# A change to a kernel

A Trainium2 kernel in raw Bass. Each change is traced through the code before it is run; then its result is given, and at the end why.

## The inputs

From the reference program:

~~~python
D_MODEL = 1024
BATCH = 1
SEQ = 256
DEPTH = 1
A_HEADS = 8
A_HEAD_DIM = 128
IDX_HEADS = 8
IDX_DIM = 64
TOPK_MAX = 256
Q_BLOCK = 128
REL_BUCKETS = 32
REL_MAX_DIST = 128
B_HEADS = 8
B_HEAD_DIM = D_MODEL // B_HEADS
B_CHUNK = 64
C_HEADS = 4
C_QK_DIM = 256
C_V_DIM = 512
C_CHUNK = 128
N_GROUPS = 4
EXPERTS_PER_GROUP = 8
N_EXPERTS = N_GROUPS * EXPERTS_PER_GROUP
EXPERT_TOPK = 2
D_EXPERT = 512
EPS = 1e-6
A_WIDTH = A_HEADS * A_HEAD_DIM
B_WIDTH = B_HEADS * B_HEAD_DIM
C_QK_WIDTH = C_HEADS * C_QK_DIM
C_V_WIDTH = C_HEADS * C_V_DIM
IN_SPLITS = (A_WIDTH, A_WIDTH, A_WIDTH, IDX_HEADS * IDX_DIM, IDX_DIM, IDX_HEADS,
             B_WIDTH, B_WIDTH, B_WIDTH, B_WIDTH,
             C_QK_WIDTH, C_QK_WIDTH, C_V_WIDTH, C_V_WIDTH,
             D_MODEL, D_MODEL, D_MODEL)
N_IN = sum(IN_SPLITS)
DEPTH_2 = 2
N_A = DEPTH_2 // 2
N_B = DEPTH_2 - N_A
D_FF = ((8 * D_MODEL // 3 + 127) // 128) * 128
FFN_RES_SCALE = 0.5
D_A = 2 * D_MODEL
CHUNK = 128
SGU_GROUPS = 8
def setup_inputs(seed=0):
    out = dict(first_inputs(seed))
    for name, value in second_inputs(seed + 1).items():
        if name != "x":
            out[name + "_2"] = value
    return out
def setup_inputs(seed=0):
    import zlib
    import numpy as np
    out = dict(_drawn_inputs(seed))
    spreads = {}
    factors = {'norm2_g': 2.765,
     'hgrn_norm_g': 4.145,
     'router_group_b': 64.0,
     'router_expert_b': 8.0,
     'ffn_norm_2': 3.866,
     'mix_norm_2': 3.916,
     'a_ln_g_2': 33.074,
     'a_ln_b_2': 32.238,
     'a_b_s_2': 4.81,
     'kv_norm_2': 20.349,
     'final_norm_2': 8.328}
    for name, (base, spread) in spreads.items():
        noise = np.random.default_rng([zlib.crc32(name.encode()), seed]).standard_normal(out[name].shape)
        drawn = base * np.exp(spread * noise) if base else spread * noise
        out[name] = jnp.asarray(drawn.astype(out[name].dtype))
    for name, factor in factors.items():
        out[name] = (out[name] * factor).astype(out[name].dtype)
    return out
~~~

## The kernel

This version passes the check below. Parts that the changes do not touch are left out, as marked.

~~~python
from contextlib import ExitStack
import numpy as np
import concourse.bass as bass
from concourse import mybir
F32 = mybir.dt.float32
F32R = mybir.dt.float32r
U32 = mybir.dt.uint32
I32 = mybir.dt.int32
ALU = mybir.AluOpType
ACT = mybir.ActivationFunctionType
AX = mybir.AxisListType.X
NR = 5
# ... lines 13 to 16 left out
BIG = 1e30
# ... lines 18 to 22 left out
C_ID, C_ONE, C_J, C_SU, C_SL, C_UI, C_IOTA, C_CM = range(0, 1024, 128)
C_LV = 1024
# ... lines 25 to 38 left out
class Waits:
    def __init__(self, e, at, dry):
        self.e, self.at, self.dry, self.past = e, at, dry, {}
    def wait_ge(self, *key):
        if key not in self.at:
            assert self.dry, key
            return
        s, v = self.at[key]
        if self.past.get(id(s), 0) < v:
            self.past[id(s)] = v
# ... lines 49 to 55 stand in the diff
        for b in list(self.gens):
            for _ in range(b[1]):
                if next(b[0], "end") == "end":
                    self.gens.remove(b)
                    break
    def join(self):
        while self.gens:
            if next(self.gens[0][0], "end") == "end":
                self.gens.pop(0)
# ... lines 65 to 67 left out
        self.succ, self.final, self.raw, self.after = None, None, None, None
        if prev:
            prev.succ = self
class Piece:
    def __init__(self, seq, load, view, n, ada=None, **info):
        self.seq, self.load, self.view, self.n, self.ada = seq, load, view, n, ada
        self.j = len(seq)
        self.g, self.k, self.m, self.b = [info.get(q) for q in "gkmb"]
        self.end, self.name, self.kind = info.get("end", False), info.get("name"), info.get("kind")
        self.width = info.get("width", 512)
        self.after = None
        load.final = self
        seq.append(self)
# ... lines 81 to 90 left out
def build(nc, a, out, scr):
    with ExitStack() as ctx:
        base = (nc.sbuf_base + 31) // 32 * 32
        placed = [0]
        def mem(off, n):
            placed[0] += 1
            return nc.alloc_sbuf_tensor_at(f"m{placed[0]}", [128, n], F32, offset=base + 4 * off)[:, :]
        def hl(offh, offl, n):
            return rv(v256(mem(offh, n))), rv(v256(mem(offl, n)))
        bank = [ctx.enter_context(nc.psum_tensor(f"bank{i}", [128, 512], F32)) for i in range(8)]
        signals, at, prefix = {}, {}, [""]
        def then_inc(ins, name, *keys, by=1):
            name = prefix[0] + name
            if name not in signals:
                signals[name] = Signal(ctx.enter_context(nc.semaphore(name)))
            s = signals[name]
            s.n += by
            for k in keys:
                at[k] = (s, s.n)
            ins.then_inc(s.sem, by)
# ... lines 111 to 114 left out
        VT = mem(22144, 128)
# ... lines 116 to 133 left out
        def K(c, n=128):
            return KC[:, c:c + n]
# ... lines 136 to 141 left out
        plan, G = [], {}
        tails, counts = {}, {}
        loads, XL, OL = [], {}, {}
        def load(dst, src, slot=None, release=None):
            if slot is None:
                kind, n = "raw", NR
                c = counts.get(kind, 0)
                counts[kind] = c + 1
                slot = (kind, c % n)
            ld = Load(len(loads), slot, tails.get(slot), dst, src, release)
            ld.raw = slots[slot]
            tails[slot] = ld
            loads.append(ld)
            return ld
        def plan_gemm1(name, W, kc, col0, ncols, width=512):
# ... lines 157 to 169 left out
        def plan_gemm2(name, W, kc, cols, evenodd=False):
# ... lines 171 to 189 left out
        def expert_src(e, s):
            W = a[("expert_w_gate", "expert_w_up", "expert_w_down")[s // 2]][0, e]
# ... lines 192 to 280 left out
        plan_gemm1("so", a["a_w_out_2"][0], 16, 0, 1024)
        plan_ffn(1)
        plan_ffn(2)
        wkv = a["w_kv_2"]
# ... lines 285 to 294 stand in the diff
            p.before = None
            if p.ada is None:
                p.slot = s % NH
                p.H, p.L = hs[p.slot][:, 0:p.n], ls[p.slot][:, 0:p.n]
# ... lines 299 to 303 left out
        def skey(p, what):
            return (what, p.j)
# ... lines 306 to 356 left out
        ST = rv(mem(26912, 2048)).rearrange("p (q n) -> p q n", q=NQ)
# ... lines 358 to 364 left out
        osg, ohg, oT = [[mem(39456 + 1024 * i + 512 * t, 512) for t in range(2)] for i in range(3)]
        oD, oG, of = mem(21504, 256), mem(21760, 64), osg[0]
# ... lines 367 to 369 left out
        class Norm:
            def __init__(self, name, gain, src, ready, oT=35360, row=None):
                self.name, self.gain, self.src, self.ready = name, gain, src, ready
                self.sq, self.ss, self.half = tiny(4), tiny(2), tiny(2)
                self.T = hl(oT, oT + 2048, 2048)
                self.row = row is not None and mem(row, 256)
        def gain_of(o):
            return lambda c: VT[:, o + c:o + c + 1]
        def halves(what, *head):
            return [[(what, *head, t, q) for t in range(2)] for q in range(2)]
        xt = [x[:, t, :] for t in range(2)]
# ... lines 381 to 387 stand in the diff
        kvT = hl(39456, 41504, 2048)
        fbuf = []
        for n in range(4):
            o = 24864 if n else 39456
            fbuf.append([rv(v256(mem(o + 512 * i, 512))) for i in range(4)] + [mem(o + 2048, 512), mem(o + 2560, 512)])
        zu, zv = mem(24864, 4096), mem(28960, 4096)
# ... lines 394 to 402 stand in the diff
            z_at[0] += n
# ... lines 404 to 419 left out
        def heads(head):
            gens, h = [], 0
            while h < 8 or gens:
                if h < 8 and len(gens) < 5:
                    gens.append(head(h))
                    h += 1
# ... lines 426 to 442 stand in the diff
            had = dict(w.past)
# ... lines 444 to 452 left out
        def tensor(e, w):
            ticks = Ticks()
            holder, turn = {}, {"m": 0, "s": 0}
            def take(which, *key):
                if which in turn:
                    i = 4 * (which == "s") + turn[which] % 4
                    turn[which] += 1
                else:
                    i = which
                if i in holder:
                    w.wait_ge("taken", holder[i])
                holder[i] = key
                where_is[key] = i
                return bank[i]
            def full(ins, *key):
                then_inc(ins, f"full{where_is[key]}", ("full", key))
            def used(ins, p, *keys):
                then_inc(ins, "used", skey(p, "used"),
                         *[("full", k) for k in keys])
            def three(o, s, m, first, last, skip=False):
                e.matmul(o, s[0], m[0], start=first, stop=False, skip_group_check=skip)
                e.matmul(o, s[0], m[1], start=False, stop=False, skip_group_check=skip)
                return e.matmul(o, s[1], m[0], start=False, stop=last, skip_group_check=skip)
# ... lines 476 to 483 stand in the diff
            def gemm1(name, X, ready, at=None):
                o = {}
                for p in walk(name):
                    if at and (p.g, p.k) in at:
                        enter(*at[p.g, p.k])
                    w.wait_ge(*skey(p, "L"))
                    for i in range(p.m):
                        k = p.k + i
                        w.wait_ge(*ready(k))
                        for t in range(2):
                            if k == 0:
                                o[t] = take("m", name, p.g, t)
                            rows = slice(128 * t, 128 * t + 128)
# ... lines 497 to 503 stand in the diff
                    if p.k == 0:
                        if kc > 8:
# ... lines 506 to 512 stand in the diff
                        w.wait_ge(*ready(k))
                        ins = three(o[p.b][:, c:c + 256], parts(p, 128 * i, 128), (X[0][:, k, :], X[1][:, k, :]),
                                    k == 0, k == kc - 1)
                    used(ins, p, *([(name, p.g, p.b) if kc > 8 else (name, p.g)] if p.end else []))
            def turn_pair(key, src, c, D=None):
                b = take("s", *key)
                for i in range(4):
# ... lines 520 to 523 left out
                    else:
                        w.wait_ge(("f2" if key[0] == "kv" else key[0]) + "D", i % 2)
# ... lines 526 to 532 left out
            def ada(g, q):
                for p in walk(("ada", g, q)):
# ... lines 535 to 545 left out
                    if g in (6, 7, 8, 9):
                        b = take("s", "adap", g)
                        half = 64 * (g % 2)
# ... lines 549 to 958 left out
            def enter(N, part):
                for t in range(2):
                    w.wait_ge(*N.ready[part][t])
                for cp in (2 * part, 2 * part + 1):
                    b = take("m", N.name, cp)
                    for i in range(4):
                        c = 2 * cp + i // 2
                        ins = e.transpose(b[:, 128 * i:128 * i + 128], N.src[i % 2][:, 128 * c:128 * c + 128], K(C_ID))
                    full(ins, N.name, cp)
            def row(N):
                b = take("s", "row", N.name)
                for t in range(2):
                    w.wait_ge(N.name + "D", t)
                    ins = e.matmul(b[:, 128 * t:128 * t + 128], K(C_ONE), nD[:, 128 * t:128 * t + 128], start=True, stop=True)
                full(ins, "row", N.name)
# ... lines 974 to 1038 left out
            def mix():
                for _ in range(9):
                    yield
                for n in range(10):
# ... lines 1043 to 1050 left out
                        full(ins, "mix", n)
                    if n >= 2:
# ... lines 1053 to 1099 stand in the diff
            w.wait_ge("ident")
            b = take("m", "c")
            full(e.transpose(b[:, 0:8], vv2[0:8, :], K(C_ID)[0:8, 0:8]), "c")
# ... lines 1103 to 1108 left out
            w.wait_ge("rows", 0)
# ... lines 1110 to 1117 left out
            w.wait_ge("rows", 1)
# ... lines 1119 to 1127 left out
            for p in walk("ik"):
                w.wait_ge(*skey(p, "L"))
# ... lines 1130 to 1133 left out
            for p in walk("iw"):
                w.wait_ge(*skey(p, "L"))
                for t in range(2):
                    b = take("m", "iw", t)
                    rows = slice(128 * t, 128 * t + 128)
# ... lines 1139 to 1169 left out
            def m1_ready(k):
# ... lines 1171 to 1184 left out
            for p in walk("kk"):
                w.wait_ge(*skey(p, "L"))
                if p.g in (1, 2):
                    enter(nm[1], p.g - 1)
                b = take("m", "kk2", p.g)
                for k in range(8):
# ... lines 1191 to 1205 stand in the diff
            split = [0]
            def inc(ins, what, *keys):
                then_inc(ins, "act_" + what, *keys)
            def taken(ins, *key, also=()):
                then_inc(ins, f"bank{where_is[key]}_act", ("taken", key), *also)
            def got(*key):
                w.wait_ge("full", key)
                return bank[where_is[key]]
            def ahead(p):
                ahead_to(reach(p))
            def ahead_to(n):
                while split[0] < n:
                    q = plan[split[0]]
                    split[0] += 1
                    if q.ada is None:
                        w.wait_ge("ld", q.load.n)
                        if q.before:
                            w.wait_ge(*skey(q.before, "used"))
                        if q.after:
                            w.wait_ge(*q.after)
                        inc(e.activation(rv(fit(q.H, q.view.shape)), q.view, ACT.Copy), "h", skey(q, "H"))
            def walk(name):
# ... lines 1228 to 1235 stand in the diff
                    if p.end and ev:
                        ev(p)
            def copier(dst, ntot=None, scale=None, key=None):
# ... lines 1239 to 1263 left out
            def turned_high(name, T, cp, gain=None):
# ... lines 1265 to 1268 left out
                else:
                    for q in range(2):
                        inc(e.activation(T[0][:, 2 * cp + q, :], b[:, 256 * q:256 * q + 256], ACT.Copy,
                                         scale=gain(2 * cp + q)), "turn", (name + "H", cp))
# ... lines 1273 to 1488 left out
            def entered(N, part, keep=False):
                high(N, part, keep)
                for t in range(2):
                    square(N, t, part)
                if part:
                    mean_root(N)
# ... lines 1495 to 1537 left out
            def sgu_norm():
# ... lines 1539 to 1548 left out
                for _ in range(9):
                    yield
# ... lines 1551 to 1583 stand in the diff
                then_inc(e.dma_start(vv0[o:o + n, :], ap.rearrange("(r n) -> r n", n=128)), "rows_in0", ("rows", 0), by=16)
# ... lines 1585 to 1593 left out
            then_inc(e.dma_start(vv3[9:17, :], a["final_norm_g"].rearrange("(r n) -> r n", n=128)), "rows_in1", ("rows", 1),
# ... lines 1595 to 1614 left out
            first = [p.j for p in G["first"]]
# ... lines 1616 to 1740 left out
            ffn(1, nf[2])
            ffn(2, keep=True)
            for p in walk("kk"):
# ... lines 1744 to 1764 stand in the diff
            then_inc(e.dma_start(out[0, 128:256, :], x[:, 1, :]), "out1", ("out_done", 1), by=16)
        acc_free = {7: ("full", ("ada", 6)), 9: ("full", ("ada", 8)), 5: ("full", ("ada", 4)), 11: ("full", ("ada", 10)),
                    6: ("oaL", 1), 8: ("full", ("co", 3, 1)), 10: ("bs", "B", 3)}
        def vector(e, w):
            ticks = Ticks()
            split = [0]
            links = [0]
            def inc(ins, what, *keys):
                then_inc(ins, "dve_" + what, *keys)
            def taken(ins, *key, also=()):
                then_inc(ins, f"bank{where_is[key]}_dve", ("taken", key), *also)
            def got(*key):
                w.wait_ge("full", key)
                return bank[where_is[key]]
            def then(ins):
                links[0] += 1
                then_inc(ins, "dve_chain", ("chain", links[0]))
                w.wait_ge("chain", links[0])
            def ahead(p):
                ahead_to(reach(p))
            def ahead_to(n):
                while split[0] < n:
# ... lines 1787 to 1791 left out
                    w.wait_ge(*skey(q, "H"))
                    if q.before:
                        w.wait_ge(*skey(q.before, "used"))
                    inc(e.tensor_tensor(rv(fit(q.L, q.view.shape)), q.view, fit(q.H, q.view.shape), ALU.subtract), "l",
                        skey(q, "L"))
            def modulation(p):
                g, q = p.ada
                n = mine.get((g, q), 4)
                w.wait_ge("ld", p.load.n)
                w.wait_ge("cs")
                for k in range(n):
# ... lines 1803 to 1810 left out
                    inc(ins, "ada", ("adak", g, q, k), *([("ada", g, q), skey(p, "L")] if k == n - 1 else []))
            def walk(name):
# ... lines 1813 to 1820 stand in the diff
                    if p.end and ev:
                        ev(p)
            def run_ada(g, q):
                for p in walk(("ada", g, q)):
# ... lines 1825 to 1827 left out
                    kind, half = g // 2, g % 2
# ... lines 1829 to 1856 left out
            def turned_low(name, T, cp, gain=None):
                b = got(name, cp)
                w.wait_ge(name + "H", cp)
                if gain is None:
                    H, L = [z.rearrange("p c n -> p (c n)")[:, 512 * cp:512 * cp + 512] for z in T]
# ... lines 1862 to 1869 left out
            def split_low(name, T, src):
                for i in range(2):
                    w.wait_ge(name + "H", i)
                    H, L = [z.rearrange("p c n -> p (c n)")[:, 1024 * i:1024 * i + 1024] for z in T]
# ... lines 1874 to 1914 left out
                def masked(hf, li):
                    for t in range(2):
                        b = got("hgl", hf, li, t)
                        w.wait_ge("taken", ("hgl", hf, li - 1, t) if li else ("hgd", hf, t))
                        mk = K(C_LV + 128 * li).bitcast(U32).unsqueeze(1).to_broadcast([128, 4, 128])
                        taken(e.copy_predicated(hgA[:, :, 128 * t:128 * t + 128], mk,
                                                b[:, :].rearrange("p (g n) -> p g n", g=4)), "hgl", hf, li, t)
# ... lines 1922 to 2048 left out
                        taken(e.tensor_tensor(rt["bias"], b[:, 0:36], rB, ALU.add), "rbias")
            def mg_low(j):
                w.wait_ge("mgH", j)
                o = slice(512 * j, 512 * j + 512)
                H, L = [z.rearrange("p c n -> p (c n)")[:, o] for z in mgT]
# ... lines 2054 to 2279 left out
            def entered(N, part, keep=False):
                low(N, part, keep)
                if part:
                    factor(N)
                    then(e.reciprocal(N.ss, N.ss))
                    at[(N.name + "rec",)] = at.get(("chain", links[0]))
                    if N.row:
                        factor_out(N)
            def row(N):
                b = got("row", N.name)
                taken(e.tensor_copy(N.row, b[:, 0:256]), "row", N.name, also=[(N.name + "row",)])
                w.wait_ge(N.name + "row")
            def ffn(n, then_=None, keep=False, enters=None):
# ... lines 2293 to 2303 left out
                def ev_up(c):
# ... lines 2305 to 2311 left out
                    H, L = [z.rearrange("p c n -> p (c n)") for z in fb[2 * (c % 2):2 * (c % 2) + 2]]
# ... lines 2313 to 2346 left out
            def sgu_norm():
# ... lines 2348 to 2358 left out
                for half in range(2):
                    for i in range(2):
                        v = zv[:, 2048 * i + 1024 * half:2048 * i + 1024 * half + 1024]
                        o = slice(1024 * half, 1024 * half + 1024)
                        w.wait_ge("vc", i, half)
                        inc(e.tensor_tensor(v, v, lng[:, o], ALU.mult), "sgu", ("vg", i, half))
                        yield
                        w.wait_ge("vg", i, half)
# ... lines 2367 to 2380 left out
            def ev_add(key):
                def ev(p):
                    for t in range(2):
                        b = got(p.name, p.g, t)
# ... lines 2385 to 2425 stand in the diff
                o, v = where[g // 2] + 4 * (g % 2), 4 * g
                taken(e.tensor_tensor(cols[:, o:o + 4], b[:, 0:512:128], VT[:, v:v + 4], ALU.add), "ada", g, also=[("cols", g)])
            def gains(half):
                w.wait_ge("cols", 2 + half)
# ... lines 2430 to 2442 left out
            def h_low(cp):
                w.wait_ge("hG", cp)
                w.wait_ge("hH", cp)
                H, L = [z.rearrange("p c n -> p (c n)")[:, 512 * cp:512 * cp + 512] for z in hT]
                inc(e.tensor_tensor(L, n1G, H.bitcast(F32), ALU.subtract), "turn", ("h", cp))
# ... lines 2448 to 2456 left out
            taken(e.tensor_copy(VT[:, 0:56], b[:, 0:56]), "rows", 0)
            w.wait_ge("taken", ("rows", 0))
# ... lines 2459 to 2470 left out
            taken(e.tensor_copy(V2[:, 8:25], b[:, 128:145]), "rows", 1, also=[("vt",)])
# ... lines 2472 to 2583 left out
            for p in walk("so"):
                if (p.g, p.k) == (1, 8):
                    entered(nf[1], 0)
                if p.end:
                    ev_add("xsg")(p)
# ... lines 2589 to 2598 stand in the diff
                      also=[("kk2", p.g)])
            for p in walk("kk"):
# ... lines 2601 to 2608 stand in the diff
                    taken(e.scalar_tensor_tensor(out=v256(qq[:, 512 * i:512 * i + 512]), in0=v256(b[:, :]), scalar=0.125,
# ... lines 2610 to 2626 stand in the diff
            ticks = Ticks()
            def inc(ins, what, *keys):
                then_inc(ins, "pool_" + what, *keys)
            def run(name, ev=None):
# ... lines 2631 to 2638 stand in the diff
                def begin(hf):
# ... lines 2640 to 2645 left out
                    w.wait_ge("kk")
                    inc(e.tensor_copy(K_, bk[:, 1024 * hf:1024 * hf + 1024]), "hgrn", ("hgK", hf))
                def level(hf, li):
# ... lines 2649 to 2651 left out
                    Pv, Sv, Kv, kv = [z.rearrange("p (n two h) -> p n two h", two=2, h=h)
# ... lines 2653 to 2703 left out
            def branch(name):
                for i in range(4):
# ... lines 2706 to 2710 left out
                        inc(e.tensor_tensor(m, m, gs[name][:, o:o + n], ALU.add), "mg", ("mg", name, i, b), ("bs", name, i))
# ... lines 2712 to 2733 stand in the diff
            w.wait_ge("h", 3)
            ticks.spawn(hgrn())
# ... lines 2736 to 2751 left out
            for dst, src in ((rW[:, :, 0:4], a["router_group_w"][0].rearrange("(k p) n -> p k n", p=128)),
                             (rW[:, :, 4:36], a["router_expert_w"][0].rearrange("(k p) n -> p k n", p=128)),
                             (rB[:, 0:4], a["router_group_b"][0].partition_broadcast(128)),
                             (rB[:, 4:36], a["router_expert_b"][0].partition_broadcast(128))):
# ... lines 2756 to 2769 stand in the diff
            def fetch(ld):
                if ld.prev:
                    w.wait_ge(*(ld.prev.release or skey(ld.prev.final, "L")))
                then_inc(e.dma_start(ld.dst(ld.raw), ld.src), f"ld_{ld.slot[0]}{ld.slot[1]}", ("ld", ld.n), by=16)
# ... lines 2774 to 2780 left out
            def run(*names):
                for name in names:
                    for p in G[name]:
                        ahead(p)
            def first(kind, n):
                return next(ld for ld in loads if ld.slot == (kind, n))
            def branch(name):
                for i in range(4):
# ... lines 2789 to 2791 left out
                    if g in (4, 10) and q:
                        kind = g // 2
                        if kind == 2:
                            w.wait_ge(*skey(G["Aw3"][-1], "used"))
# ... lines 2796 to 2844 left out
            for q in range(NQ):
                for s in range(6):
                    if (q, s) == (NQ - 1, 3):
                        when(e, w, overflow)
                    if (q, s) == (NQ - 1, 5):
                        for ld in XL["set", q, s]:
                            w.wait_ge(*ld.prev.release)
                        for i in range(2):
                            for ld in XL["set", q, s]:
                                o = slice(1024 * i, 1024 * i + 1024)
                                then_inc(e.dma_start(ld.raw[:, o], ld.src[:, o]), f"ld_last{i}{ld.slot[0]}{ld.slot[1]}",
# ... lines 2856 to 2877 left out
            for n in (1, 2):
                for c in range(12):
                    if c < 11:
# ... lines 2881 to 2887 stand in the diff
                if c < 11:
# ... lines 2889 to 2900 left out
        block = ctx.enter_context(nc.Block())
# ... lines 2902 to 2905 left out
def constants():
    p, j = np.arange(128)[:, None], np.arange(128)[None, :]
    f = lambda z: np.broadcast_to(z, (128, 128)).astype(np.float32)
    parts = [f(p == j), f(1.0), f(p + j == 127), f(p < j), f(p > j), f(p <= j), f(j), f(np.where(j <= p, 0.0, -BIG))]
# ... lines 2910 to 2922 left out
    return np.ascontiguousarray(np.concatenate(parts, axis=1).astype(np.float32))
# ... lines 2924 to 2950 left out
~~~

## The check

Each version is built for the chip and then run in the instruction-level simulator with its race detector on. The run must end, and the outputs must be finite and agree with the reference within bounds. A version can fail by a data race, a semaphore race, a deadlock, NaN or inf, wrong values, a read of memory that it has not written, or a refusal by the build. The simulator fills memory that was never written with NaN and refuses most reads of bytes that still belong to an earlier tile. The race detector takes semaphore waits and drains, with what follows from them, as order. Queue order serves between TensorE's matmuls and transposes, except in the row-tile case below; on another engine it does not order a compute instruction's write after an earlier compute instruction's read, whatever the distance. It also counts as data races, when nothing orders them, two engines on one PSUM bank and 32-partition quadrant, reads included; two matmuls from different row tiles of one tiling mode into one bank and quadrant; and two Pool instructions in which different Q7 cores both read or both write the same 16 partitions, the cores being counted from each operand's start partition. A wait on an engine's compute instruction covers its earlier compute instructions. Most reads of SBUF or PSUM bytes last written under another tensor's name are refused, padding included.

## Change 1, to the kernel above

~~~diff
--- before.py
+++ after.py
@@ -49,7 +49,7 @@
             self.e.wait_ge(s.sem, v)
 class Ticks:
     def __init__(self):
-        self.gens, self.ended, self.all = [], set(), False
+        self.gens = []
     def spawn(self, gen, rate=1):
         self.gens.append([gen, rate])
     def tick(self):
@@ -285,10 +285,19 @@
         ld = load(lambda r: r.rearrange("p (k n) -> p k n", n=256), wkv[:, 0:256].rearrange("(k p) n -> p k n", p=128))
         G["kk"] = [Piece(plan, ld, ld.raw.rearrange("p (k n) -> p k n", n=256)[:, :, 64 * j:64 * j + 64]
                          .unsqueeze(2).to_broadcast([128, 8, 2, 64]), 1024, g=j) for j in range(4)]
-        plan_gemm1("vv", wkv, 8, 256, 256, width=256)
         for i in range(4):
+            if i == 3:
+                plan_gemm1("vv", wkv, 8, 256, 256, width=256)
             plan_gemm2(f"q{i}", a["b_w_q_2"][0], 8, [256 * i])
-        plan_gemm1("bo", a["b_w_o_2"][0], 8, 0, 1024)
+        G["bo"] = []
+        for half in range(2):
+            two = [load(lambda r: r[:, 0:2048].rearrange("p (k n) -> p k n", n=512),
+                        a["b_w_o_2"][0][512 * half:512 * half + 512, 512 * g:512 * g + 512]
+                        .rearrange("(k p) n -> p k n", p=128)) for g in range(2)]
+            for q in range(2):
+                for g in range(2):
+                    G["bo"].append(Piece(plan, two[g], two[g].raw[:, 1024 * q:1024 * q + 1024], 1024, name="bo", g=g,
+                                         k=4 * half + 2 * q, m=2, end=half == 1 and q == 1))
         plan_ffn(3)
         s, had = 0, [None] * NH
         for p in plan:
@@ -381,7 +390,7 @@
         nf = [Norm("f0", lambda c: fgain[:, c:c + 1], y, halves("y", NQ - 1), row=21504),
               Norm("f1", gain_of(72), xt, halves("xsg"), row=21760),
               Norm("f2", gain_of(80), xt, halves("xe", 1), row=21504),
-              Norm("f3", gain_of(88), xt, halves("xb"), oT=39456, row=21504)]
+              Norm("f3", gain_of(88), xt, halves("xb"), row=21504)]
         nm = [Norm("m0", gain_of(96), xt, halves("xe", 0)),
               Norm("m1", gain_of(104), xt, halves("xe", 2), row=21760)]
         r1 = tiny(2)
@@ -394,9 +403,10 @@
         wsr, ws = mem(43552, 1024), mem(47664, 1024)
         lng, lnb = mem(48688, 2048), mem(50736, 2048)
         sT = hl(39456, 43552, 4096)
-        kk, vv, qq, mk3 = mem(27936, 1024), mem(28960, 512), mem(29472, 2048), mem(31520, 384)
-        osT = hl(35360, 37408, 2048)
-        so_ = [43552 + 1536 * i for i in range(6)] + [31904, 33440, 24864, 26400, 39456, 40992]
+        kk, vv, qq = mem(27936, 1024), mem(28960, 512), mem(29472, 2048)
+        gone, SLI = mem(20736, 768), mem(22016, 128)
+        osT = hl(39456, 41504, 2048)
+        so_ = [43552 + 1536 * i for i in range(6)] + [31904, 33440, 24864, 26400, 35360, 36896]
         sbuf = [[mem(o, 1536) for o in so_[3 * j:3 * j + 3]] for j in range(4)]
         z_at = [0]
         def tmp(n):
@@ -426,17 +436,6 @@
                 for g in list(gens):
                     if next(g, "end") == "end":
                         gens.remove(g)
-                yield
-        def batches(one, ticks):
-            gens, tick, started = {}, 0, 0
-            while started < 4 or gens:
-                if started < 4 and tick >= started and f"q{started}" in ticks.ended and (started < 2 or ticks.all):
-                    gens[started] = one(started)
-                    started += 1
-                for j in list(gens):
-                    if next(gens[j], "end") == "end":
-                        del gens[j]
-                tick += 1
                 yield
         def when(e, w, body):
             w.wait_ge("gi")
@@ -476,8 +475,6 @@
             def walk(name):
                 for p in G[name]:
                     yield p
-                    if p.end:
-                        ticks.ended.add(p.name)
                     ticks.tick()
             def parts(p, o, n):
                 return rv(p.H)[:, o:o + n], rv(p.L)[:, o:o + n]
@@ -497,7 +494,7 @@
                             ins = three(o[t][:, 0:p.width], (X[0][:, k, rows], X[1][:, k, rows]),
                                         parts(p, i * p.width, p.width), k == 0, p.end and i == p.m - 1)
                     used(ins, p, *([(name, p.g, t) for t in range(2)] if p.end else []))
-            def gemm2(name, X, ready, kc=8):
+            def gemm2(name, X, ready, kc=8, at="m"):
                 o = {}
                 for p in walk(name):
                     w.wait_ge(*skey(p, "L"))
@@ -506,7 +503,7 @@
                             if p.b == 0:
                                 o = {b: take("m", name, p.g, b) for b in range(2)}
                         elif p.b == 0:
-                            o[0] = o[1] = take("m", name, p.g)
+                            o[0] = o[1] = take(at, name, p.g)
                     c = 0 if kc > 8 else 256 * p.b
                     for i in range(8):
                         k = p.k + i
@@ -1053,47 +1050,90 @@
                         w.wait_ge("taken", ("mix", n - 2))
                         turn_pair(("sT", n - 2), zu.rearrange("p (t n) -> p t n", t=2), 2 * n - 4)
                     yield
-            def sb_batch(j):
-                l_, t_, z_ = sbuf[j]
-                def L(z, h):
-                    return z[:, 384 * h:384 * h + 384]
-                for h in range(4):
-                    r = slice(64 * (h % 2), 64 * (h % 2) + 64)
-                    c = 256 * ((4 * j + h) // 2)
+            def stick():
+                PLACE = (0, 2, 1, 3)
+                def logits(j):
                     w.wait_ge("qq", j)
                     w.wait_ge("kk2", 3)
-                    b = take("s", "sz", j, h)
-                    k_ = kk[r, 256 * j:256 * j + 256]
-                    e.matmul(b[:, 0:256], k_[:, 0:128], qq[r, c:c + 256], start=True, stop=True)
-                    full(e.matmul(b[:, 256:384], k_[:, 128:256], qq[r, c + 128:c + 256], start=True, stop=True), "sz", j, h)
-                    if h == 1:
-                        yield
-                yield
-                yield
-                yield
-                for h in range(4):
-                    sp = L(t_, h)
-                    b = take("s", "sc", j, h)
-                    w.wait_ge("ssp", j, h)
-                    e.matmul(b[:, 0:256], K(C_SL), sp[:, 0:256], start=True, stop=False)
-                    e.matmul(b[:, 128:256], K(C_ONE), sp[:, 256:384], start=False, stop=True)
-                    full(e.matmul(b[:, 256:384], K(C_SL), sp[:, 256:384], start=True, stop=True), "sc", j, h)
-                    if h == 1:
-                        yield
-                yield
-                yield
-                yield
-                for h in range(4):
-                    if h % 2 == 0:
-                        b = take("s", "sbo", j, h // 2)
-                    o = slice(64 * (h % 2), 64 * (h % 2) + 64)
-                    w.wait_ge("sa", j, h)
+                    b = [take(4 + i, "sz", j, i) for i in range(3)]
+                    def block(h, u):
+                        r = slice(64 * (h % 2), 64 * (h % 2) + 64)
+                        c = 256 * ((4 * j + h) // 2) + (0, 128, 128)[u]
+                        k_ = kk[r, 256 * j + 128 * (u // 2):256 * j + 128 * (u // 2) + 128]
+                        n = 3 * PLACE[h] + u
+                        return e.matmul(b[n // 4][:, 128 * (n % 4):128 * (n % 4) + 128], k_, qq[r, c:c + 128], start=True,
+                                        stop=True, skip_group_check=True)
+                    block(2, 1)
+                    then_inc(block(2, 2), "stick", ("szm", j))
+                    for two in (((0, 0), (3, 0)), ((0, 1), (3, 1)), ((0, 2), (3, 2)), ((2, 0), (1, 2))):
+                        for h, u in two:
+                            block(h, u)
+                    w.wait_ge("szm", j)
+                    block(1, 0)
+                    ins = block(1, 1)
+                    then_inc(ins, "stick", *[("full", ("sz", j, i)) for i in range(3)])
+                def sums(j, first):
+                    b = [take(first + i, "sc", j, i) for i in range(3)]
+                    sp = sbuf[j][1]
+                    for n in range(12):
+                        w.wait_ge("ssp", j, n // 6)
+                        o = b[n // 4][:, 128 * (n % 4):128 * (n % 4) + 128]
+                        ins = e.matmul(o, SLI, sp[:, 128 * n:128 * n + 128], start=True, stop=n % 3 != 1, skip_group_check=True)
+                        if n % 3 == 1:
+                            ins = e.matmul(o, K(C_ONE), sp[:, 128 * n + 128:128 * n + 256], start=False, stop=True,
+                                           skip_group_check=True)
+                        if n % 4 == 3:
+                            full(ins, "sc", j, n // 4)
+                def values(j):
+                    b = take(7, "sbo", j)
+                    w.wait_ge("sa", j)
                     w.wait_ge("vv", 1)
                     v = [vv[:, 256 * i + 64 * j:256 * i + 64 * j + 64] for i in range(2)]
-                    e.matmul(b[o, 0:256], v[0], L(l_, h)[:, 0:256], start=True, stop=False)
-                    ins = e.matmul(b[o, 128:256], v[1], L(l_, h)[:, 256:384], start=False, stop=True)
-                    if h % 2:
-                        full(ins, "sbo", j, h // 2)
+                    for h in range(4):
+                        o, c = slice(64 * (h % 2), 64 * (h % 2) + 64), 256 * (h // 2)
+                        l_ = sbuf[j][0][:, 384 * PLACE[h]:384 * PLACE[h] + 384]
+                        e.matmul(b[o, c:c + 256], v[0], l_[:, 0:256], start=True, stop=False, skip_group_check=True)
+                        ins = e.matmul(b[o, c + 128:c + 256], v[1], l_[:, 256:384], start=False, stop=True,
+                                       skip_group_check=True)
+                    full(ins, "sbo", j)
+                for step in range(15):
+                    if step == 0:
+                        row(nm[1])
+                    if step in (5, 7, 9, 12):
+                        j = (5, 7, 9, 12).index(step)
+                        sums(j, 4 if j > 1 else 0)
+                    if step in (8, 10, 12, 14):
+                        values(step // 2 - 4)
+                    if step in (2, 4, 6, 10):
+                        logits((2, 4, 6, 10).index(step))
+                    yield
+            def values_in():
+                b = take(7, "vv", 0)
+                for p in walk("vv"):
+                    w.wait_ge(*skey(p, "L"))
+                    for i in range(4):
+                        k = p.k + i
+                        w.wait_ge("kv", k // 2)
+                        for t in range(2):
+                            rows = slice(128 * t, 128 * t + 128)
+                            ins = three(b[:, 256 * t:256 * t + 256], (kvT[0][:, k, rows], kvT[1][:, k, rows]),
+                                        parts(p, 256 * i, 256), k == 0 and t == 0, k == 7, True)
+                    used(ins, p, *([("vv", 0)] if p.end else []))
+            def attention_out():
+                o = {}
+                for p in walk("bo"):
+                    w.wait_ge(*skey(p, "L"))
+                    for i in range(2):
+                        k = p.k + i
+                        w.wait_ge("osT", k // 2)
+                        for t in range(2):
+                            if k == 0:
+                                o[p.g, t] = take((3, 0, 1, 2)[2 * p.g + t], "bo", p.g, t)
+                            rows = slice(128 * t, 128 * t + 128)
+                            ins = three(o[p.g, t][:, :], (osT[0][:, k, rows], osT[1][:, k, rows]), parts(p, 512 * i, 512),
+                                        k == 0, k == 7)
+                    used(ins, p, *([("bo", p.g, t) for t in range(2)] if p.end else []))
+                turn["m"] = 3
             def h_ready(k):
                 return ("h", k // 2)
             w.wait_ge("c")
@@ -1191,15 +1231,14 @@
                     w.wait_ge("kv", k // 2)
                     ins = three(b[:, 0:256], parts(p, 128 * k, 128), (kvT[0][:, k, :], kvT[1][:, k, :]), k == 0, k == 7)
                 used(ins, p, ("kk2", p.g))
-            gemm1("vv", kvT, lambda k: ("kv", k // 2))
-            row(nm[1])
+            ticks.spawn(stick())
             for i in range(4):
-                gemm2(f"q{i}", nm[1].T, m1_ready)
-                if i == 0:
-                    ticks.spawn(batches(sb_batch, ticks))
-            ticks.all = True
+                if i == 3:
+                    values_in()
+                gemm2(f"q{i}", nm[1].T, m1_ready, at=(3, 7, 3, 3)[i])
+            attention_out()
             ticks.join()
-            gemm1("bo", osT, lambda k: ("osT", k // 2), {(1, 4): (nf[3], 0)})
+            enter(nf[3], 0)
             ffn(3)
         def scalar(e, w):
             ticks = Ticks()
@@ -1228,8 +1267,6 @@
                 for p in G[name]:
                     ahead(p)
                     yield p
-                    if p.end:
-                        ticks.ended.add(p.name)
                     ticks.tick()
             def run(name, ev=None):
                 for p in walk(name):
@@ -1551,33 +1588,35 @@
                 for cp in range(8):
                     turned_high("sT", sT, cp)
                     yield
-            def sb_batch(j):
-                l_, t_, z_ = sbuf[j]
-                def L(z, h):
-                    return z[:, 384 * h:384 * h + 384]
-                for h in range(4):
-                    b = got("sz", j, h)
-                    taken(e.activation(L(z_, h), b[:, 0:384], ACT.Copy), "sz", j, h, also=[("szz", j, h)])
-                    if h == 1:
-                        yield
-                yield
-                w.wait_ge("sbt", j, 3)
-                inc(e.activation(l_, t_, ACT.Exp), "sb", ("sbe", j))
-                w.wait_ge("sbe", j)
-                inc(e.activation(l_, l_, ACT.Ln, bias=1.0), "sb", ("sbl", j))
-                yield
-                yield
-                yield
-                yield
-                w.wait_ge("taken", ("sc", j, 3))
-                inc(e.activation(l_, z_, ACT.Exp), "sb", ("sba", j))
-                yield
-                yield
-                for h in range(4):
-                    if h % 2:
-                        b = got("sbo", j, h // 2)
-                        w.wait_ge(*skey(G["q3"][-1], "used"))
-                        inc(e.activation(osT[0][:, 2 * j + h // 2, :], b[:, 0:256], ACT.Copy), "sb", ("osH", 2 * j + h // 2))
+            def stick():
+                def shares(j):
+                    l_, t_, z_ = sbuf[j]
+                    w.wait_ge("szz", j, 2)
+                    inc(e.activation(l_, z_, ACT.Abs), "sb", ("sbt", j))
+                    w.wait_ge("sbt", j)
+                    inc(e.activation(l_, l_, ACT.Exp, scale=-1.0), "sb", ("sbe", j))
+                def logarithm(j):
+                    l_ = sbuf[j][0]
+                    w.wait_ge("sbe", j)
+                    inc(e.activation(l_, l_, ACT.Ln, bias=1.0), "sb", ("sbl", j))
+                def weights(j):
+                    l_, t_, z_ = sbuf[j]
+                    w.wait_ge("szc", j, 2)
+                    inc(e.activation(l_, z_, ACT.Exp), "sb", ("sa", j))
+                def out_high(j):
+                    b = got("sbo", j)
+                    inc(e.activation(osT[0].rearrange("p c n -> p (c n)")[:, 512 * j:512 * j + 512], b[:, :], ACT.Copy), "sb",
+                        ("osH", j))
+                for step in range(16):
+                    if step in (9, 11, 13, 15):
+                        out_high((step - 9) // 2)
+                    if step in (6, 8, 10, 13):
+                        weights((6, 8, 10, 13).index(step))
+                    if step in (3, 5, 7, 11):
+                        shares((3, 5, 7, 11).index(step))
+                    if step in (4, 6, 8, 11):
+                        logarithm((4, 6, 8, 11).index(step))
+                    yield
             then_inc(e.dma_start(KC[:, 0:256], a["consts"][:, 0:256]), "id_in", ("ident",), by=16)
             o = 0
             for ap, n in ((a["ada_b"][0], 48), (a["norm1_g"][0], 8)):
@@ -1744,21 +1783,19 @@
                 if p.g in (1, 2):
                     entered(nm[1], p.g - 1)
             def ev_vv(p):
+                b = got("vv", 0)
                 for t in range(2):
-                    b = got("vv", 0, t)
                     o = 256 * t
-                    taken(e.activation(vv[:, o:o + 256], b[:, 0:256], ACT.Copy, scale=nf[2].ss[:, t:t + 1]), "vv", 0, t,
-                          also=[("vv", t)])
-            run("vv", ev_vv)
+                    ins = e.activation(vv[:, o:o + 256], b[:, o:o + 256], ACT.Copy, scale=nf[2].ss[:, t:t + 1])
+                taken(ins, "vv", 0, also=[("vv", 1)])
+            ticks.spawn(stick())
             for i in range(4):
+                if i == 3:
+                    run("vv", ev_vv)
                 run(f"q{i}")
-                if i == 0:
-                    ticks.spawn(batches(sb_batch, ticks))
-            ticks.all = True
+            run("bo")
             ticks.join()
-            for p in walk("bo"):
-                if (p.g, p.k) == (1, 4):
-                    entered(nf[3], 0)
+            entered(nf[3], 0)
             ffn(3)
             squares("end", fj, sse, x, [[("xe", 3, t, i) for i in range(2)] for t in range(2)])
             w.wait_ge("out", 1)
@@ -1813,8 +1850,6 @@
                 for p in G[name]:
                     ahead(p)
                     yield p
-                    if p.end:
-                        ticks.ended.add(p.name)
                     ticks.tick()
             def run(name, ev=None):
                 for p in walk(name):
@@ -2385,41 +2420,45 @@
                         o = x[:, t, 512 * p.g:512 * p.g + 512]
                         taken(e.tensor_tensor(o, o, b[:, :], ALU.add), p.name, p.g, t, also=[(key, t, p.g)])
                 return ev
-            def sb_batch(j):
-                l_, t_, z_ = sbuf[j]
-                def L(z, h):
-                    return z[:, 384 * h:384 * h + 384]
-                for h in range(4):
-                    w.wait_ge("szz", j, h)
-                    inc(e.scalar_tensor_tensor(out=L(t_, h), in0=L(z_, h), scalar=-1.0, in1=L(z_, h), op0=ALU.mult,
-                                               op1=ALU.min), "sb", ("sbt", j, h))
-                    if h == 1:
-                        yield
-                yield
-                yield
-                w.wait_ge("sbl", j)
-                then(e.scalar_tensor_tensor(out=l_, in0=z_, scalar=0.0, in1=l_, op0=ALU.max, op1=ALU.add))
-                at[("sbsp", j)] = at.get(("chain", links[0]))
-                for h in (0, 2):
-                    inc(e.tensor_tensor(L(t_, h), L(l_, h), mk3, ALU.mult), "sb", ("ssp", j, h))
-                then(e.tensor_tensor(z_, z_, l_, ALU.subtract))
-                yield
-                for h in range(4):
-                    b = got("sc", j, h)
-                    taken(e.tensor_tensor(L(z_, h), L(z_, h), b[:, 0:384], ALU.subtract), "sc", j, h)
-                    if h == 1:
-                        yield
-                yield
-                yield
-                w.wait_ge("sba", j)
-                for h in (0, 2):
-                    inc(e.tensor_tensor(L(l_, h), L(l_, h), mk3, ALU.mult), "sb", ("sa", j, h))
-                yield
-                for c in (2 * j, 2 * j + 1):
-                    b = got("sbo", j, c % 2)
-                    w.wait_ge("osH", c)
-                    taken(e.tensor_tensor(osT[1][:, c, :], b[:, 0:256], osT[0][:, c, :].bitcast(F32), ALU.subtract),
-                          "sbo", j, c % 2, also=[("osL", c)] + ([("osT", c // 2)] if c % 2 else []))
+            def stick():
+                def masked(j):
+                    z_ = sbuf[j][2]
+                    for i in range(3):
+                        b = got("sz", j, i)
+                        w.wait_ge("mk")
+                        taken(e.tensor_tensor(z_[:, 512 * i:512 * i + 512], b[:, :], gone[:, 128 * i:128 * i + 512], ALU.add), "sz",
+                              j, i, also=[("szz", j, i)])
+                def softplus(j):
+                    l_, t_, z_ = sbuf[j]
+                    w.wait_ge("sbl", j)
+                    w.wait_ge("szz", j, 2)
+                    for q in range(2):
+                        o = slice(768 * q, 768 * q + 768)
+                        inc(e.scalar_tensor_tensor(out=t_[:, o], in0=z_[:, o], scalar=0.0, in1=l_[:, o], op0=ALU.max,
+                                                   op1=ALU.add), "sb", ("ssp", j, q))
+                def less(j):
+                    z_ = sbuf[j][2]
+                    for i in range(3):
+                        b = got("sc", j, i)
+                        o = slice(512 * i, 512 * i + 512)
+                        taken(e.tensor_tensor(z_[:, o], z_[:, o], b[:, :], ALU.subtract), "sc", j, i, also=[("szc", j, i)])
+                def out_low(j):
+                    b = got("sbo", j)
+                    w.wait_ge("osH", j)
+                    H, L = [z.rearrange("p c n -> p (c n)")[:, 512 * j:512 * j + 512] for z in osT]
+                    taken(e.tensor_tensor(L, b[:, :], H.bitcast(F32), ALU.subtract), "sbo", j, also=[("osT", j)])
+                for step in range(16):
+                    if step == 0:
+                        row(nm[1])
+                    if step in (5, 7, 9, 12):
+                        softplus((5, 7, 9, 12).index(step))
+                    if step in (6, 8, 10, 13):
+                        less((6, 8, 10, 13).index(step))
+                    if step in (9, 11, 13, 15):
+                        out_low((step - 9) // 2)
+                    if step in (3, 5, 7, 11):
+                        masked((3, 5, 7, 11).index(step))
+                    yield
             first = [p.j for p in G["first"]]
             def columns(g):
                 b = got("ada", g)
@@ -2589,10 +2628,9 @@
             ticks.join()
             ffn(1, nf[2])
             ffn(2, keep=True)
-            e.tensor_copy(mk3[:, 0:128], K(C_SU))
-            e.tensor_copy(mk3[:, 128:256], K(C_ONE))
-            inc(e.tensor_copy(mk3[:, 256:384], K(C_SU)), "sb", ("mk",))
-            w.wait_ge("mk")
+            for i, c in enumerate((C_SU, C_ONE, C_SU) * 2):
+                e.tensor_scalar(gone[:, 128 * i:128 * i + 128], K(c), -1.0, BIG, ALU.add, ALU.mult)
+            inc(e.tensor_tensor(SLI, K(C_SL), K(C_ID), ALU.add), "sb", ("mk",))
             def ev_kk(p):
                 b = got("kk2", p.g)
                 taken(e.tensor_tensor(kk[:, 256 * p.g:256 * p.g + 256], b[:, 0:256], nf[2].row, ALU.mult), "kk2", p.g,
@@ -2601,8 +2639,6 @@
                 if p.g in (1, 2):
                     entered(nm[1], p.g - 1)
                 ev_kk(p)
-            run("vv")
-            row(nm[1])
             def ev_q(i):
                 def ev(p):
                     b = got(p.name, 0)
@@ -2610,17 +2646,16 @@
                                                  in1=nm[1].row.unsqueeze(1).to_broadcast([128, 2, 256]), op0=ALU.mult,
                                                  op1=ALU.mult), p.name, 0, also=[("qq", i)])
                 return ev
+            ticks.spawn(stick())
             for i in range(4):
+                if i == 3:
+                    run("vv")
                 run(f"q{i}", ev_q(i))
-                if i == 0:
-                    ticks.spawn(batches(sb_batch, ticks))
-            ticks.all = True
-            ticks.join()
             for p in walk("bo"):
-                if (p.g, p.k) == (1, 4):
-                    entered(nf[3], 0)
                 if p.end:
                     ev_add("xb")(p)
+            ticks.join()
+            entered(nf[3], 0)
             ffn(3)
             final("end", sse, [x[:, i, :] for i in range(2)], fg[1], "out")
         def gpsimd(e, w):
@@ -2631,8 +2666,6 @@
                 for p in G[name]:
                     if p.end and ev:
                         ev(p)
-                    if p.end:
-                        ticks.ended.add(p.name)
                     ticks.tick()
             def hgrn():
                 S_, Q_, K_, E_ = hg
@@ -2712,22 +2745,6 @@
                     run(f"{name}g{i}")
                     run(f"{name}w{i}", ev_out if name != "A" else None)
                     run(("ada", *adas[name][i]))
-            def sb_batch(j):
-                l_, t_, z_ = sbuf[j]
-                def L(z, h):
-                    return z[:, 384 * h:384 * h + 384]
-                for _ in range(3):
-                    yield
-                w.wait_ge("sbsp", j)
-                w.wait_ge("mk")
-                for h in (1, 3):
-                    inc(e.tensor_tensor(L(t_, h), L(l_, h), mk3, ALU.mult), "sb", ("ssp", j, h))
-                for _ in range(4):
-                    yield
-                w.wait_ge("sba", j)
-                for h in (1, 3):
-                    inc(e.tensor_tensor(L(l_, h), L(l_, h), mk3, ALU.mult), "sb", ("sa", j, h))
-                yield
             e.memset(eps[:, 0:1], EPS)
             inc(e.memset(eps[:, 1:2], LN_EPS), "eps", ("eps",))
             w.wait_ge("consts")
@@ -2756,14 +2773,6 @@
                 then_inc(e.dma_start(dst, src), "router_in", ("router",), by=16)
             branch("C")
             when(e, w, lambda: w.wait_ge("ov_y"))
-            run("kk")
-            run("vv")
-            for i in range(4):
-                run(f"q{i}")
-                if i == 0:
-                    ticks.spawn(batches(sb_batch, ticks))
-            ticks.all = True
-            ticks.join()
         def sync(e, w):
             split = [0]
             fetched = set()
@@ -2881,7 +2890,7 @@
                         run(f"f{n}g{c}", f"f{n}u{c}")
                     if c:
                         run(f"f{n}o{c - 1}")
-            run("kk", "vv", "q0", "q1", "q2", "q3", "bo")
+            run("kk", "q0", "q1", "q2", "vv", "q3", "bo")
             w.wait_ge("xb", 1, 1)
             then_inc(e.dma_start(fg[1], a["final_norm_2"].partition_broadcast(128)), "fg_in1", ("fg", "out"), by=16)
             for c in range(12):
~~~

### Trace

**Step 1. The hunks in order.**
- `Ticks` loses `ended` and `all`.
- The plan moves "vv" to just before "q3". "bo" becomes 8 pieces from 4 loads, interleaved over g.
- `nf[3]` takes the default `oT=35360`.
- `mk3` goes. `gone` is at 20736 (768 words) and `SLI` at 22016 (128). `osT` moves to 39456, and `sbuf[3][1:]` to 35360 and 36896.
- `batches` goes, and `walk` no longer records names.
- `gemm2` gets `at`. TensorE gets `stick`, `values_in`, `attention_out`, then `enter(nf[3], 0)`.
- ScalarE and VectorE get `stick` and drop `sb_batch`; vv is evicted from one bank; masks are built additively.
- Pool loses its share and its `run`s. Sync's order follows the plan.

**Step 2. Leftover names and plan order.** `ended`, `all`, `mk3`, `batches`, `sbsp` and `sba` have no remaining use in the printed code. Tensor, scalar and vector walk kk, q0, q1, q2, vv, q3, bo; sync runs the same order. Pool's removed `ssp`/`sa` halves for h = 1, 3 are now produced by VectorE's `softplus` and ScalarE's `weights`.

**Step 3. The bo pieces.** Each load brings 512 rows by 512 columns into `r[:, 0:2048]` as four k-blocks. Piece q takes columns 1024q to 1024q+1023, which is k = 4·half+2q and the next. The order is (k0, g0), (k0, g1), (k2, g0) and so on to (k6, g1). `end` falls on the last piece of each g. `attention_out` starts at k = 0 and stops at k = 7, on banks 3, 0 for g0 and 1, 2 for g1. `load.final` is the q = 1 piece. The indices agree.

**Step 4. Step numbers.** Each q has two pieces (b = 0, 1), vv two, bo eight: indices 0-1 q0, 2-3 q1, 4-5 q2, 6-7 vv, 8-9 q3, 10-17 bo. Generator step s runs after piece s. The 16 steps fit in 18 ticks.

**Step 5. Can a wait close a cycle?**
- First trip: `row` at step 0 on tensor and vector precedes `ev_q(0)` at piece 1. logits(0) runs at 2, masked(0) and shares(0) at 3, logarithm at 4, softplus and sums at 5, less and weights at 6, values(0) at 8 with "vv" from piece 7, out_high and out_low at 9. Tensor piece 10 needs ("osT", 0).
- Middle trip: sums(2) is at 9, less(2) and weights(2) at 10. Tensor's step 10 does values(1), then logits(3), which needs banks 4-6 back from less(2). That is vector step 10, which needs only sums(2).
- Step 11: out_low(1) comes before masked(3), and shares(3) and logarithm(3) follow. Piece 12 needs osT 1, given at step 11.
- Last: softplus(3) and sums(3) at 12, values(2) also at 12, less(3) and weights(3) at 13, osT 2 at 13 before piece 14; values(3) at 14, osT 3 at 15 before piece 16.

Every wait points to an equal or earlier step with a consistent order inside the step. `reach` is left out; a look-ahead that waits on `before` pieces no later than the current one adds no cycle.

**Step 6. Banks.** Bank 3: q0, q2, q3, then bo(0,0). Bank 7: q1, vv, sbo 0-3. Banks 4-6: sz 0, 1, 2, sc 2, sz 3, sc 3. Banks 0-2: sc 0, sc 1, then bo. `take` waits `"taken", holder[i]` each time, with matching keys such as ("q1", 0) and ("vv", 0). bo stays open over pieces 10-17 while `stick` uses only 4-7. No shared bank is open twice.

**Step 7. Do row tiles collide in logits?** Odd h reads partitions 64-127, even h 0-63. With n = 3·PLACE[h]+u, bank 0 holds h0 and h2 u0, all low. Bank 2 holds h1 u2 and h3, all high. Bank 1 mixes h2 u1, u2 with h1 u0, u1. The PSUM page of the Trainium skill says different row tiles writing one bank collide. Here `w.wait_ge("szm", j)` follows the increment on `block(2, 2)` and stands before `block(1, 0)`. The mixed bank is guarded. The "stick" semaphore is raised by TensorE alone, 2j+1 then 2j+2, and the final increment covers the earlier blocks.

**Step 8. Accumulate bits.** In `values_in` only k = 0, t = 0 starts; t = 1's first matmul finds cleared bits and overwrites, as the PSUM page describes. In `sums`, the ones-matmul directly follows its own start, before another start clears the bank. In `values`, h = 2 starts after h = 0 has finished, and clearing bits leaves the data. Right sums result.

**Step 9. Values.** `gone` is (K−1)·1e30, so 0 or −1e30, in the pattern SU, ONE, SU twice. Bank i begins at block 4i, congruent to i mod 3, and `gone[:, 128*i:128*i+512]` reaches 768 at most. A masked z gives exp(−1e30) = 0, Ln(1) = 0, max = 0, hence sp = 0; later exp gives 0. `SLI` includes the identity and so replaces the old z − l. For n%3 == 1 the added block n+1 is key block 1, in the same ssp half. No infinity arises.

**Step 10. Overlaid SBUF.**
- `sbuf[3]` at 35360-38432 lies on `nm[1].T`. masked(3) needs sz 3, which needs qq 3, which needs all q3 matmuls. Closed.
- `osT` lies on `kvT`. The first write waits sbo 0, issued after ("vv", 1), so kvT is finished.
- `nf[3].T` lies on sbuf[3]'s t and z. Its writes wait on transposes issued after values(3), which waited sa 3 and hence the exp's read.
- `gone` ends at 21504 and SLI at 22144, where f3's row and VT begin. What else used 20736 is in lines left out.

**Step 11. Read-then-write on one engine.** less writes z after softplus has read it: sc(j,0) requires ssp(j,0), covering 0-767, and sc(j,1) requires ssp(j,1) through n = 6. weights overwrites l after `szc`, which follows the read of l. The in-place Exp and Ln wait on sbt and sbe. The six `gone` writes and SLI are covered by "mk"; tensor inherits that through ssp. Each is ordered by a semaphore, not by the queue.

**Step 12. Weighing.** No certain fault stands in the printed lines. The riskiest new access is masked(3) writing over `nm[1].T`, closed by `w.wait_ge("qq", j)` ahead of sz 3; next is bank 1's mixed row tiles, closed by `szm`. The remaining doubt is the unseen neighbours of 20736, and whatever shares 35360 late on. The forecast is a pass.

Verdict before the run: it passes the check (chance of passing: 80 in 100).

### Result

The version passed the check. It also gave the right result on a Trainium2 chip.

## Why change 1 passed

A near version failed with a data race:

~~~text
PsumBankConflict: PSUM bank conflict (core 0): PE WRITE(bank4) and the earlier PE WRITE(bank4) both use PSUM bank 4, partitions 0-31, and nothing orders them: the earlier instruction is PE instruction #9833 and engine PE is only synchronized with PE instructions through #9808. PSUM collision: two Tensor Engine matmuls from different row tiles (stationary operands at SBUF partitions 0 and 64, tiling mode 64x128) write the same PSUM bank quadrant (partitions 0-127 and 0-127) without ordering. The PE array runs different row tiles of one tiling mode concurrently; on trn2 this is NRT error 1004 (PSUM_COLLISION) at 4 or more fp32 columns per matmul and silently wrong sums at 1-2 columns.
[cut]
~~~

From that version to this one (the hunks that bear on the fault; one other is left out):

~~~diff
--- before.py
+++ after.py
@@ -1052,31 +1052,37 @@
                     yield
             def stick():
+                PLACE = (0, 2, 1, 3)
                 def logits(j):
                     w.wait_ge("qq", j)
                     w.wait_ge("kk2", 3)
                     b = [take(4 + i, "sz", j, i) for i in range(3)]
-                    for u in range(3):
-                        for h in range(4):
-                            r = slice(64 * (h % 2), 64 * (h % 2) + 64)
-                            c = 256 * ((4 * j + h) // 2) + (0, 128, 128)[u]
-                            k_ = kk[r, 256 * j + 128 * (u // 2):256 * j + 128 * (u // 2) + 128]
-                            n = 3 * h + u
-                            ins = e.matmul(b[n // 4][:, 128 * (n % 4):128 * (n % 4) + 128], k_, qq[r, c:c + 128], start=True,
-                                           stop=True, skip_group_check=True)
+                    def block(h, u):
+                        r = slice(64 * (h % 2), 64 * (h % 2) + 64)
+                        c = 256 * ((4 * j + h) // 2) + (0, 128, 128)[u]
+                        k_ = kk[r, 256 * j + 128 * (u // 2):256 * j + 128 * (u // 2) + 128]
+                        n = 3 * PLACE[h] + u
+                        return e.matmul(b[n // 4][:, 128 * (n % 4):128 * (n % 4) + 128], k_, qq[r, c:c + 128], start=True,
+                                        stop=True, skip_group_check=True)
+                    block(2, 1)
+                    then_inc(block(2, 2), "stick", ("szm", j))
+                    for two in (((0, 0), (3, 0)), ((0, 1), (3, 1)), ((0, 2), (3, 2)), ((2, 0), (1, 2))):
+                        for h, u in two:
+                            block(h, u)
+                    w.wait_ge("szm", j)
+                    block(1, 0)
+                    ins = block(1, 1)
                     then_inc(ins, "stick", *[("full", ("sz", j, i)) for i in range(3)])
                 def sums(j, first):
                     b = [take(first + i, "sc", j, i) for i in range(3)]
                     sp = sbuf[j][1]
-                    for h in range(4):
-                        w.wait_ge("ssp", j, h // 2)
-                        for u in range(3):
-                            n = 3 * h + u
-                            o = b[n // 4][:, 128 * (n % 4):128 * (n % 4) + 128]
-                            ins = e.matmul(o, SLI, sp[:, 128 * n:128 * n + 128], start=True, stop=u != 1, skip_group_check=True)
-                            if u == 1:
-                                ins = e.matmul(o, K(C_ONE), sp[:, 128 * n + 128:128 * n + 256], start=False, stop=True,
-                                               skip_group_check=True)
-                            if n % 4 == 3:
-                                full(ins, "sc", j, n // 4)
+                    for n in range(12):
+                        w.wait_ge("ssp", j, n // 6)
+                        o = b[n // 4][:, 128 * (n % 4):128 * (n % 4) + 128]
+                        ins = e.matmul(o, SLI, sp[:, 128 * n:128 * n + 128], start=True, stop=n % 3 != 1, skip_group_check=True)
+                        if n % 3 == 1:
+                            ins = e.matmul(o, K(C_ONE), sp[:, 128 * n + 128:128 * n + 256], start=False, stop=True,
+                                           skip_group_check=True)
+                        if n % 4 == 3:
+                            full(ins, "sc", j, n // 4)
                 def values(j):
                     b = take(7, "sbo", j)
~~~

The easiest place to break is `logits`. Even h reads `kk` at partitions 0-63 and odd h at 64-127, so its matmuls fall in two row tiles.

The deciding rule stands in the message and on the PSUM page: different row tiles of one tiling mode must not write one bank and quadrant unordered, and queue order does not help there.

The near version used `n = 3 * h + u`. That puts head 0 at n = 0, 1, 2 and head 1 block 0 at n = 3, all in bank 4. Its `for u` / `for h` loops issue n = 0 and then n = 3 with no wait between them. That is likely the reported pair: bank 4, stationary operands at partitions 0 and 64. The message does not name the blocks.

Here `n = 3 * PLACE[h] + u` with `PLACE = (0, 2, 1, 3)` gives bank 4 to heads 0 and 2 only. Bank 6 holds head 1 block 2 and head 3 only. Bank 5 alone mixes tiles: n = 4, 5 from head 2 and n = 6, 7 from head 1. `block(2, 1)` and `block(2, 2)` go first, and `w.wait_ge("szm", j)` precedes `block(1, 0)`. The increment sits on `block(2, 2)`, and a wait on it covers the earlier block too.

The trace in hindsight. Step 7 decided it: `PLACE` separates the row tiles, and `szm` orders the one mixed bank.

Steps 7 and 12 misname the banks. "Bank 0 holds h0 and h2 u0", "Bank 2 holds h1 u2 and h3" and "bank 1's mixed row tiles" are indices into `b`. By `take(4 + i, "sz", j, i)` the PSUM banks are 4, 6 and 5.

Step 6's list leaves out `row(nm[1])`, which takes an "s" bank among 4 to 7; the wait in `take` protects it.

Step 4's two pieces per q, Step 5's `reach` and Step 10's neighbours of 20736 rest partly on left-out lines. The pass settles these doubts for the check, and the chip run gave the right result.

To carry over. When a change packs several matmuls with half-height contraction into shared PSUM banks, list each block's bank and the start partition of its stationary operand. Require a semaphore wait or an explicit drain between different row tiles of one tiling mode in one bank and quadrant, or separate banks.
